# A change to a kernel

A Trainium2 kernel in raw Bass. Each change is traced through the code before it is run; then its result is given, and at the end why.

## The inputs

From the reference program:

~~~python
D_MODEL = 1024
BATCH = 1
SEQ = 512
DEPTH = 2
HEAD_DIM = 64
H_A = D_MODEL // HEAD_DIM
KV_A = 4
G_A = H_A // KV_A
WINDOW_A = 128
BLOCK_A = 128
H_B = D_MODEL // HEAD_DIM
DILATED_GROUPS = ((128, 1), (512, 4), (2048, 16))
N_GROUPS_B = len(DILATED_GROUPS)
BLOCK_B = 64
D_FF = -(-8 * D_MODEL // (3 * 256)) * 256
RMS_EPS = 1e-6
NEG = -1e30
DEPTH_2 = 1
CTX_LEN = 256
GRID_W = 64
H_M = 8
D_HM = 64
W_M = H_M * D_HM
H_R = 8
D_HR = 64
W_R = H_R * D_HR
MIX_W = W_M + W_R
W_LORA = 64
A_LORA = 64
G_LORA = 128
CONV_K = 3
CONV_CH = 2 * W_M + 3 * W_R
SECTION_WIDTHS = (W_M, W_M, W_R, W_R, W_R, W_M, W_M, 4 * H_M, W_LORA, W_LORA, A_LORA, G_LORA)
IN_COLS = sum(SECTION_WIDTHS)
SPLIT_POINTS = tuple(int(v) for v in np.cumsum(SECTION_WIDTHS)[:-1])
CHUNK = 64
N_GROUPS = 4
E_PER_GROUP = 8
N_EXPERTS = N_GROUPS * E_PER_GROUP
TOP_K_IN_GROUP = 2
D_EXPERT = 512
MOE_BLOCK = 256
ALPHA = (2.0 * DEPTH_2) ** 0.25
BETA = (8.0 * DEPTH_2) ** -0.25
DECAY_SCALE = math.exp(-0.5)
def setup_inputs(seed=0):
    out = dict(first_inputs(seed))
    for name, value in second_inputs(seed + 1).items():
        if name != "x":
            out[name + "_2"] = value
    return out
def setup_inputs(seed=0):
    import zlib
    import numpy as np
    out = dict(_drawn_inputs(seed))
    spreads = {}
    factors = {'norm_mix': 3.337,
     'sink_a': 21.344,
     'ctx_2': 3.955,
     'c_ctx_2': 3.542,
     'm_bias_i_2': 14.157,
     'm_bias_f_2': 2.698,
     'm_norm_w_2': 4.641,
     'r_kk_2': 138.409,
     'r_ka_2': 3.158,
     'r_norm_w_2': 4.119,
     'r_norm_b_2': 19.394,
     'ln2_b_2': 2.823,
     'rt_g_b_2': 19.681,
     'rt_e_b_2': 14.563}
    for name, (base, spread) in spreads.items():
        noise = np.random.default_rng([zlib.crc32(name.encode()), seed]).standard_normal(out[name].shape)
        drawn = base * np.exp(spread * noise) if base else spread * noise
        out[name] = jnp.asarray(drawn.astype(out[name].dtype))
    for name, factor in factors.items():
        out[name] = (out[name] * factor).astype(out[name].dtype)
    return out
~~~

## The kernel

This version passes the check below. Parts that the changes do not touch are left out, as marked.

~~~python
import itertools
from contextlib import ExitStack, contextmanager, nullcontext
import numpy as np
import concourse.bass as bass
from concourse import mybir
F32 = mybir.dt.float32
F32R = mybir.dt.float32r
U32 = mybir.dt.uint32
FLAG = mybir.dt.bfloat16
ALU = mybir.AluOpType
ACT = mybir.ActivationFunctionType
AX = mybir.AxisListType
P = 128
D = 1024
DC = D // P
# ... lines 16 to 18 left out
HEADS = 16
D_FF = -(-8 * D // (3 * 256)) * 256
FC = D_FF // P
BLOCKS = 16
UNIT = BLOCKS * P
RING = 4
# ... lines 25 to 30 left out
U_V_B = 3 * DC * DC // BLOCKS
U_QK_B = 3
WARM_UP = 24
class Weights:
    def __init__(self, ring, stream, loaded, used, hi_ready, lo_ready, units):
        self.ring, self.stream, self.loaded, self.used, self.units = ring, stream, loaded, used, units
# ... lines 37 to 42 left out
    def write_hi(self, act, j, i):
        n = self.at + i
        act.wait_ge(self.loaded[n % RING], 16 * (j + (n // RING + 1)))
# ... lines 46 to 48 left out
    def write_hi_by(self, dve, i):
        n = self.at + i
        dve.wait_ge(self.loaded[n % RING], 16 * (n // RING + 1))
# ... lines 52 to 70 left out
    def load(self, sp, n):
        sp.dma_start(self.ring[n % RING][:, :], self.stream[n]).then_inc(self.loaded[n % RING], 16)
    def refill(self, sp, i):
        n = self.at + i
        sp.wait_ge(self.used, n + 1)
        sp.dma_start(self.ring[n % RING][:, :], self.stream[n + RING]).then_inc(self.loaded[n % RING], 16)
    def feed(self, sp, units, ahead=RING, first=0, rounds=0, between=None):
        def one(j, i):
            n = self.at + i
            sp.wait_ge(self.used, j * RING + (n + 1))
            sp.dma_start(self.ring[n % RING][:, :], self.stream[j * RING + (n + RING)]).then_inc(
                self.loaded[n % RING], 16)
        last = max(0, min(units - RING + ahead, self.units - RING - self.at))
        whole = last // RING
        if between is not None:
            for i in range(rounds * RING):
                one(0, i)
            between()
        if whole > 1:
            with sp.Fori(rounds, whole) as j:
                for i in range(RING):
                    one(j, i)
        else:
            whole = 0
        for i in range(max(first, whole * RING), last):
            one(0, i)
def over(eng, count, step, body, least=2):
# ... lines 98 to 108 left out
class Core:
    def __init__(self, nc):
        self.nc, self.retired, self.open, self.kept = nc, [], None, {}
    def semaphores(self, name, names):
        if self.open is not None:
            return self.kept[name]
        fresh = [self.nc.alloc_semaphore(f"{name}_{n}") for n in names]
        if self.retired:
            self.nc.clear_and_free_semaphores(self.retired)
        self.retired = fresh
        return fresh
    @contextmanager
    def joined(self, stages):
        self.kept = {name: [self.nc.alloc_semaphore(f"{name}_{n}") for n in names] for name, names in stages}
# ... lines 123 to 131 left out
class Normed:
    NAMES = ("h_hi_ready", "h_lo_ready", "summed", "mean_ready", "root_ready", "rstd_ready", "turned", "columns_ready")
    def __init__(self, ctx, nc, c, x, h, gain, name, columns=0, fresh=False):
        self.name = name
        self.c, self.x, self.h, self.gain, self.columns, self.fresh = c, x, h, gain, columns, fresh
        self.squares = ctx.enter_context(nc.sbuf_tensor(f"{name}_squares", [P, 2, T], F32)) if fresh else None
        self.before = None
    def names(self):
        return self.NAMES + (Squares.NAMES if self.fresh else ())
    def use(self, semaphores):
        n = len(self.NAMES)
        (self.h_hi_ready, self.h_lo_ready, self.summed, self.mean_ready, self.root_ready, self.rstd_ready, self.turned,
         self.columns_ready) = semaphores[:n]
        if self.fresh:
            self.sq = Squares(self.c, self.x, self.squares, semaphores[n:n + 2])
        return semaphores[len(self.names()):]
    def gain_of(self, k):
        return self.c.cols[:, self.gain + k:self.gain + k + 1]
    def early(self, name, squares):
        self.use(self.c.semaphores(name, self.NAMES))
        self.before = squares
# ... lines 153 to 188 left out
    def mean(self, dve):
        dve.wait_ge(self.summed, 1)
        dve.tensor_scalar(self.c.rstd[:, :], self.c.bank[5], 1.0 / D, EPS, ALU.mult, ALU.add).then_inc(self.mean_ready, 1)
    def tensor(self, pe):
# ... lines 193 to 196 left out
        pe.matmul(self.c.bank[5], self.c.ones[:, :], self.c.squares[:, :], start=True, stop=True).then_inc(self.summed, 1)
# ... lines 198 to 204 left out
class Squares:
    NAMES = ("squared", "added_up")
    def __init__(self, c, x, tmp, semaphores):
        self.c, self.x, self.tmp = c, x, tmp
        self.squared, self.added = semaphores
# ... lines 210 to 223 left out
def ffn_stage(nc, c, w, h, x, name, normed, next_gain=None, ahead=1, rows=(), then=None, stored=None):
    with ExitStack() as ctx:
        def sb(n, shape, dt=F32):
            return ctx.enter_context(nc.sbuf_tensor(f"{name}_{n}", shape, dt))
        hidden = sb("hidden_hi", [P, FC, T], F32R), sb("hidden_lo", [P, FC, T], F32R)
        silu, whole = sb("silu", [P, 2, T]), sb("whole", [P, 2, T])
        squares_of = sb("squares", [P, 2, T])
        zsum = sb("zsum", [P, T]) if next_gain is not None else None
        (squares, added_up, gated, up_ready, z_added, sums_done, gate_done, silu_ready, whole_ready, hidden_hi_ready, hidden_ready, down_done,
         added) = c.semaphores(name, FFN_NAMES)
# ... lines 234 to 238 left out
        with c.block() as block:
# ... lines 240 to 254 left out
            def _(pe):
# ... lines 256 to 289 left out
                if next_gain is not None:
# ... lines 291 to 293 left out
                    pe.matmul(bank[6], c.ones[:, :], c.squares[:, :], start=True, stop=True).then_inc(sums_done, 1)
# ... lines 295 to 358 left out
class ContextNorm:
    NAMES = ("ctx_loaded", "ctx_step", "ctx_var_ready", "ctx_root_ready", "ctx_rstd_ready", "ctx_normed", "ctx_turned", "ctx_placed", "ctx_hi_ready",
             "ctx_lo_ready", "ctx_stored")
    def __init__(self, c, of, room, small, scale, shift, kept):
        self.c, self.of, self.scale, self.shift, self.kept = c, of, scale, shift, kept
        self.rows, self.src, *self.parts = room
        self.parts_of, self.stats, self.rstd = small
    def use(self, semaphores):
        (self.loaded, self.step, self.var_ready, self.root_ready, self.rstd_ready, self.normed, self.turned, self.placed, self.hi_ready,
         self.lo_ready, self.stored) = semaphores
    def load(self, sp):
        for j in range(CTX // P):
            sp.dma_start(self.rows[:, j, :], self.of[:, j, :]).then_inc(self.loaded, 16)
    def store(self, sp):
        sp.wait_ge(self.hi_ready, DC)
        sp.dma_start(self.kept[0], self.parts[0][:, :, :].bitcast(F32)).then_inc(self.stored, 16)
        sp.wait_ge(self.lo_ready, DC)
        sp.dma_start(self.kept[1], self.parts[1][:, :, :].bitcast(F32)).then_inc(self.stored, 16)
    def moments(self, dve):
        dve.wait_ge(self.loaded, 16 * (CTX // P))
# ... lines 379 to 419 left out
def out_stage(nc, c, w, o, parts, x, name, then, kept=None, context=None):
    BANKS = 7 if context else 8
    with ExitStack() as ctx:
        chunk_done, added, o_hi_ready, o_ready, x_back, squared, added_up, parts_read, *more = c.semaphores(name, None)
# ... lines 424 to 430 left out
        with c.block() as block:
            @block.sync
            def _(sp):
                if context:
                    context.load(sp)
                if kept is not None:
                    sp.wait_ge(o_ready, DC)
                    sp.dma_start(x[:, :, :], kept).then_inc(x_back, 16)
# ... lines 439 to 522 left out
def project_a_stage(nc, c, w, h, x, x_of, ident, gain, q, k_, v, scale, constants):
    KVC = 2
    bank = c.bank
    with ExitStack() as ctx:
        normed = Normed(ctx, nc, c, x, h, gain, "proj_a", columns=1, fresh=True)
        fresh = c.semaphores("proj_a", normed.names() + ("chunk_done", "copied", "v_done", "v_copied", "scale_loaded",
                                                        "constants_loaded"))
        chunk_done, copied, v_done, v_copied, scale_loaded, constants_loaded = normed.use(fresh)
        with nc.Block() as block:
            @block.sync
            def _(sp):
# ... lines 534 to 543 left out
                sp.wait_ge(constants_loaded, 16 * len(constants))
# ... lines 545 to 589 left out
            def _(dve):
# ... lines 591 to 604 left out
                        dve.tensor_tensor(k_[:, m_ - DC, :], bank[m_ % 4][:, :], c.rstd[:, :], ALU.mult).then_inc(copied, 1)
                for t in range(TT):
                    if t < TT - 1:
                        dve.wait_ge(v_done, t + 1)
                    else:
                        dve.wait_ge(w.used, w.at + U_QKV_A)
# ... lines 611 to 626 stand in the diff
        act.wait_ge(self.cond_loaded, 16)
        act.activation(room, room, ACT.Silu).then_inc(self.cond_ready, 1)
# ... lines 629 to 658 stand in the diff
        dve.wait_ge(self.summed, len(self.steps))
        dve.wait_ge(self.bias_loaded, 16)
        mod, mod1, both = self.mod, self.mod1, self.both
        step = chain_of(dve, self.step)
        step(dve.tensor_tensor(mod[:, :, 0], mod[:, :, 0], mod[:, :, 1], ALU.add), False)
        step(dve.tensor_tensor(mod1[:, 0:both, 0], mod1[:, 0:both, 0], mod1[:, 0:both, 1], ALU.add))
        step(dve.tensor_tensor(mod[:, :, 0], mod[:, :, 0], self.bias[:, :], ALU.add), False)
        step(dve.tensor_tensor(mod[:, 0:both, 1], mod1[:, 0:both, 0], self.bias[:, 0:both], ALU.add))
        step(dve.tensor_scalar(mod1[:, :, 0], mod[:, :, 0], 1.0, None, ALU.add), False)
        step(dve.tensor_scalar(mod1[:, 0:both, 1], mod[:, 0:both, 1], 1.0, None, ALU.add))
class PairItem:
    def __init__(self, heads, slopes, dist, scores, values, out):
        self.heads, self.slopes, self.dist, self.scores, self.values, self.out = heads, slopes, dist, scores, values, out
        self.keys = dist.shape[-1]
ATTENTION_NAMES = ("scores_done", "biased", "negtop_ready", "sink_shifted", "prob_ready", "sunk_ready", "total_ready", "rden_ready", "prob_scaled",
                   "turned", "probT_ready", "out_done", "out_copied", "pair_chunk_done", "pair_chunk_copied")
def attention_stage(nc, c, w, items, name, sink, project=None, modulation=None, copied=()):
    N = len(items)
    WIDE = max(i.keys for i in items)
    DEEP = 2 if WIDE <= T else 1
# ... lines 679 to 681 left out
    with ExitStack() as ctx:
        def sb(n, shape):
            return ctx.enter_context(nc.sbuf_tensor(f"{name}_{n}", shape, F32))
        prob = sb("prob", [P, SB, 2, WIDE])
        probT = sb("probT", [P, 2, WIDE])
        top, negtop, den, sunk, total, rden = (sb(n, [P, N, 2]) for n in ("top", "negtop", "den", "sunk", "total", "rden"))
        (scores_done, biased, negtop_ready, sink_shifted, prob_ready, sunk_ready, total_ready, rden_ready, prob_scaled,
         turned, probT_ready, out_done, out_copied, pair_chunk_done, pair_chunk_copied) = c.semaphores(name, ATTENTION_NAMES)
        if modulation:
            modulation.place(ctx, nc)
        O = c.bank[6]
        per = project.chunks if project else 0
        pairs = project.pairs if project else 0
        in_pair = N // pairs if pairs else N + 1
        def S(i, half):
            return c.bank[2 * half + i % 2] if DEEP == 2 else c.wide[half]
# ... lines 698 to 719 left out
        with c.block() as block:
# ... lines 721 to 730 left out
            def _(pe):
# ... lines 732 to 772 left out
                for i in range(N + LAG + 1):
                    chunks = chunks_after(i)
                    if i < N:
                        it = items[i]
                        if i >= DEEP:
                            pe.wait_ge(biased, 2 * (i - DEEP) + 2)
# ... lines 779 to 784 left out
                    for chunk in chunks[:-1]:
                        pair_chunk(*chunk)
                    if LAG + 1 <= i:
                        values(i - LAG - 1)
                    for chunk in chunks[-1:]:
                        pair_chunk(*chunk, range(DC // 2))
                    if LAG <= i < N + LAG:
                        transposes(i - LAG, 0)
                    for chunk in chunks[-1:]:
                        pair_chunk(*chunk, range(DC // 2, DC))
# ... lines 795 to 797 left out
            def _(dve):
# ... lines 799 to 805 left out
                    dve.reciprocal(rden[:, i, :], src[:, i, :]).then_inc(rden_ready, 1)
                    dve.wait_ge(rden_ready, i + 1)
                    keys = items[i].keys
                    for half in HALVES:
                        dve.tensor_scalar(prob[:, i % SB, half, 0:keys], prob[:, i % SB, half, 0:keys], rden[:, i, half:half + 1], None,
                                          ALU.mult).then_inc(prob_scaled, 1)
# ... lines 812 to 818 stand in the diff
                for j in range(per):
                    project.copy(dve, w, 0, j, pair_chunk_done, pair_chunk_copied)
                    if j >= 1:
                        sums(2)
                for i in range(N + LAG + 1):
                    if i < N:
# ... lines 825 to 828 left out
                        for half in HALVES:
                            dve.tensor_tensor_reduce(prob[:, i % SB, half, 0:it.keys], S(i, half)[:, 0:it.keys], it.dist, -it.slopes[half],
                                                     -3e38, ALU.add, ALU.max, top[:, i, half:half + 1]).then_inc(biased, 1)
                        dve.wait_ge(biased, 2 * i + 2)
                        dve.tensor_scalar(negtop[:, i, :], top[:, i, :], -1.0, None, ALU.mult).then_inc(negtop_ready, 1)
                        if sink is not None:
                            at = it.heads[0]
# ... lines 836 to 860 stand in the diff
                        modulation.finish(dve)
                    if i == N:
                        w.write_hi_by(dve, project.units if project else 0)
                    if i == N + 1:
                        if project:
                            dve.wait_ge(w.lo_ready, w.split_at(w.at + project.units))
                        w.write_lo(dve, 0, project.units if project else 0)
            @block.scalar
            def _(act):
# ... lines 870 to 873 left out
                def write_hi(n):
                    w.write_hi(act, 0, n)
                    if n >= 2:
                        w.refill(act, n - 2)
                for j in range(0, per, 2):
                    write_hi(j // 2 + 1)
                for i in range(N + LAG):
# ... lines 881 to 889 left out
                    due = [unit_of(*chunk) for chunk in chunks_after(i)]
# ... lines 891 to 908 left out
def attention_a_items(q, k_, v, dist, o):
    items = []
    for m in range(DC):
        heads = [m // 4 * 8 + m % 4 + 4 * half for half in range(2)]
        kvs = [m // 4 * 2 + half for half in range(2)]
        rows = [slice(half * DH, (half + 1) * DH) for half in range(2)]
        for b in range(TT):
            first, last = max(0, b - 1), min(TT, b + 2)
# ... lines 917 to 927 left out
def attention_b_items(qk, v, dist, o):
    items = []
    for m in range(DC):
        heads = [2 * m, 2 * m + 1]
        rows = [slice(half * DH, (half + 1) * DH) for half in range(2)]
        cols = [slice(h * DH, (h + 1) * DH) for h in heads]
        buf = qk[m % 2]
        for r in range(TT):
# ... lines 936 to 943 left out
            items.append(PairItem(heads, [slopes()[h] for h in heads], dist[:, r, :], scores, values,
                                  o[:, m, :].rearrange("p (i r) -> p r i", r=4)[:, r, :]))
    return items
class ProjectB:
    chunks, pairs, units = 6, DC, U_QK_B * DC
    def __init__(self, c, h, qk, scale):
        self.c, self.h, self.qk, self.scale = c, h, qk, scale
# ... lines 951 to 954 left out
    def copy(self, eng, w, pair, j, done, copied):
        n = pair * self.chunks + j
# ... lines 957 to 960 left out
        src, dst, rstd = self.bank_of(pair, j), self.qk[pair % 2][:, j, :], self.c.rstd[:, :]
        if j != 1:
            src, rstd = (v.rearrange("p (i r) -> p r i", r=4) for v in (src, rstd))
            dst = dst.rearrange("p (r i) -> p r i", r=4)
        if j % 2 == 0:
            eng.scalar_tensor_tensor(out=dst, in0=src, scalar=self.scale[:, pair:pair + 1], in1=rstd, op0=ALU.mult, op1=ALU.mult).then_inc(copied, 1)
# ... lines 967 to 973 stand in the diff
        copied_act, copied_dve, dist_loaded, dist_ready, constants_loaded = c.semaphores("v_b", V_B_NAMES)
        def columns(n, t):
            return c.rstd_columns[:, min(n // 2, 1), t:t + 1]
        with c.block() as block:
            @block.sync
            def _(sp):
                sp.wait_ge(x_added, DC)
                sp.dma_start(whole_dist[:, :, :], dist[1]).then_inc(dist_loaded, 16)
# ... lines 982 to 989 stand in the diff
                for n in range(w.split, U_V_B + 1):
                    w.write_lo(pool, 0, n)
            @block.tensor
            def _(pe):
                for n in range(6):
# ... lines 995 to 1016 left out
            def _(act):
                w.write_hi(act, 0, 1)
                normed.root(act)
                modulation.silu(act, cond)
                for n in range(6):
# ... lines 1022 to 1030 left out
                    if n == 2:
                        act.wait_ge(dist_loaded, 16)
                        act.copy(dist[0], whole_dist[:, :, :]).then_inc(dist_ready, 1)
            @block.vector
            def _(dve):
                normed.vector(dve)
                for n in range(6):
                    dve.wait_ge(w.used, w.at + 2 * n + 2)
# ... lines 1039 to 1044 stand in the diff
MC = DM // P
NH = 8
CTX = 256
TA = CTX + T
TAT = TA // P
GRID_W = 64
# ... lines 1051 to 1059 left out
E_GROUPS, E_EACH = 4, 8
# ... lines 1061 to 1065 left out
class Entry:
    NAMES = ("zeroed", "mean_ready", "floor_ready", "power_ready", "power_root_ready", "x_scale_ready", "centered", "squared", "square_summed", "power_turned",
             "var_ready", "var_root_ready", "scale_ready", "scaled", "placed", "h_hi_ready", "h_lo_ready", "x_ready", "loaded", "stored")
    def __init__(self, c, x, kept, h, room, gain, scale, shift, pads, loads):
        self.c, self.x, self.kept, self.h, self.scale, self.shift, self.pads, self.loads = c, x, kept, h, scale, shift, pads, loads
        self.z, self.sq = room[:, 0:DC, :], room[:, DC:DC + 2, :]
        self.mean, self.floor, self.x_scale, self.z_scale = (room[:, DC + 2 + n, :] for n in range(4))
        self.gain = lambda k: c.cols[:, gain + k:gain + k + 1]
    def use(self, semaphores):
        (self.zeroed, self.mean_ready, self.floor_ready, self.power_ready, self.power_root_ready, self.x_scale_ready, self.centered, self.squared,
         self.square_summed, self.power_turned, self.var_ready, self.var_root_ready, self.scale_ready, self.scaled, self.placed, self.h_hi_ready, self.h_lo_ready,
         self.x_ready, self.loaded, self.stored) = semaphores
    def load(self, sp):
        for to, of in self.loads:
            sp.dma_start(to, of).then_inc(self.loaded, 16)
    def store(self, sp):
        sp.wait_ge(self.x_ready, DC)
        sp.dma_start(self.kept, self.x[:, :, :]).then_inc(self.stored, 16)
    def finish(self, sp):
        sp.wait_ge(self.loaded, 16 * len(self.loads))
# ... lines 1086 to 1149 left out
ORDER = ([0, 1, 2, 3, 4, 5], [1, 0, 5, 4, 3, 2])
SIDE = (0, 32)
# ... lines 1152 to 1159 left out
    def step(ins, wait=True):
# ... lines 1161 to 1167 left out
class Gates:
# ... lines 1169 to 1174 left out
        g.bm, g.rows = self.b, (self.low, self.reset, self.m)
    def use(self, semaphores):
        (self.dve_step, self.neg_ready, self.exp_ready, self.ln_ready, self.pre_ready, self.post_ready, self.turned, self.cleared) = semaphores
# ... lines 1178 to 1188 left out
    def begin(self, dve):
        self.step = chain_of(dve, self.dve_step)
        low, b, lf = self.of(self.low), self.of(self.b), self.u.lf[0:GR, :]
        dve.wait_ge(self.cleared, 6)
        self.step(dve.tensor_scalar(low, lf, 0.0, None, ALU.min))
        dve.scalar_tensor_tensor(out=b, in0=low, scalar=2.0, in1=lf, op0=ALU.mult, op1=ALU.subtract).then_inc(self.neg_ready, 1)
# ... lines 1195 to 1209 left out
    def edges(self, dve):
# ... lines 1211 to 1214 left out
        for d in range(2):
            side = slice(SIDE[d], SIDE[d] + NH)
            last = self.m[side, ends[d]]
# ... lines 1218 to 1248 left out
def project_in_stage(nc, c, w, h, u, pads, entry, gates, constants):
    items = PROJECTED
    VALUE_BANKS = [c.bank[n] for n in (6, 7, 0, 1, 2, 3)]
    chunk_done, copied, convolved, v_copied_act, v_copied_dve, silu_done, ones_written, constants_loaded, blank, *rest = c.semaphores(
# ... lines 1253 to 1271 left out
    with nc.Block() as block:
        @block.sync
        def _(sp):
# ... lines 1275 to 1281 left out
            sp.wait_ge(constants_loaded, 16 * len(constants))
# ... lines 1283 to 1292 left out
        def _(pe):
# ... lines 1294 to 1299 left out
            pe.wait_ge(entry.loaded, 16 * len(entry.loads))
# ... lines 1301 to 1335 left out
        def _(act):
# ... lines 1337 to 1343 left out
            act.wait_ge(entry.loaded, 16 * len(entry.loads))
            for n, (kind, m) in enumerate(items):
# ... lines 1346 to 1366 left out
                elif kind == "mixed":
# ... lines 1368 to 1370 left out
                    for dst, at in ((u.li, 0), (u.lf, 64)):
                        for side in SIDE:
                            to, of = slice(side, side + NH), slice(at + side, at + side + NH)
                            act.activation(dst[to, CTX:TA], lat(n)[of, :], ACT.Identity, bias=u.bias[of, :])
                            last = act.activation(dst[to, 0:CTX], con(n)[of, :], ACT.Identity, bias=u.bias[of, :])
                    last.then_inc(copied, 1)
# ... lines 1377 to 1438 left out
def gates_stage(nc, c, u, g, constants):
    cols_copied, spread, spread_copied, constants_loaded = c.semaphores("gates", ("cols_copied", "spread", "spread_copied", "constants_loaded"))
    with nc.Block() as block:
        @block.sync
        def _(sp):
            for to, of in constants:
                sp.dma_start(to, of).then_inc(constants_loaded, 16)
            sp.wait_ge(constants_loaded, 16 * len(constants))
# ... lines 1447 to 1468 left out
def mlstm_stage(nc, c, u, g, hsum):
    with ExitStack() as ctx:
        def sb(n, shape):
            return ctx.enter_context(nc.sbuf_tensor(f"ml_{n}", shape, F32))
# ... lines 1473 to 1479 left out
        (k_turned, k_copied, kw_ready, gain_done, state_step, bm_spread, masked, exp_ready, qk_done, sc_ready, out_done,
         den_step, h_ready, h_added, sq_ready, square_summed, safe_ready) = c.semaphores("ml", (
             "k_turned", "k_copied", "kw_ready", "gain_done", "state_step", "bm_spread", "masked", "exp_ready", "qk_done",
             "sc_ready", "out_done", "den_step", "h_ready", "h_added", "sq_ready", "square_summed", "safe_ready"))
        steps = [(d, p, ORDER[d][p]) for p in range(TAT) for d in range(2)]
# ... lines 1485 to 1491 left out
        with nc.Block() as block:
# ... lines 1493 to 1573 left out
            def _(dve):
# ... lines 1575 to 1577 left out
                def mask(n):
                    d, p, t = steps[n]
                    for q in range(2):
# ... lines 1581 to 1584 left out
                        for e in range(4):
                            row = SIDE[d] + 2 * e + q
# ... lines 1587 to 1648 left out
def rwkv_prepare_stage(nc, c, u, r, f, rates_of, mask_loads, ident, begun):
    N = 2 * MC
    RB = 2
    with ExitStack() as ctx:
        def sb(n, shape):
            return ctx.enter_context(nc.sbuf_tensor(f"rp_{n}", shape, F32))
# ... lines 1655 to 1684 left out
        def sums(i):
            return c.wide[i % 2][:, :].rearrange("p (h x) -> p h x", h=2)[:, :, 0:3 * (P + 2)].rearrange("p h (j t) -> p h j t", t=P + 2)
# ... lines 1687 to 1923 left out
def rwkv_stage(nc, c, r, f, masks, hsum, mixed, mo, room):
    with ExitStack() as ctx:
        def sb(n, shape, dt=F32):
            return ctx.enter_context(nc.sbuf_tensor(f"rw_{n}", shape, dt))
# ... lines 1928 to 1941 left out
        S, S2 = [sb(f"S{d}", [P, MC, DH]) for d in both], [sb(f"S2{d}", [P, MC, DH]) for d in both]
# ... lines 1943 to 1948 left out
        loaded = fresh[0:2], fresh[2:4]
# ... lines 1950 to 1952 left out
        norm_step, var_ready, root_ready, normed, turned, mixed_ready, x_taken, root_inverted = fresh[2 * len(names):]
# ... lines 1954 to 2417 left out
class HeadNorm:
    NAMES = ("hn_heads_ready", "hn_summed", "hn_centered", "hn_squared", "hn_square_summed", "hn_var_ready", "hn_root_ready", "hn_rstd_ready",
             "hn_gain_ready", "hn_spread", "hn_shift_ready", "hn_scaled", "hn_gained", "hn_mixed_ready", "x_back")
    def __init__(self, ctx, nc, c, mixed, g, bonus):
# ... lines 2422 to 2424 left out
        self.rstd = ctx.enter_context(nc.sbuf_tensor("hn_rstd", [P, T], F32))
# ... lines 2426 to 2484 left out
class RowNorm:
    NAMES = ("norm_step", "measured", "root_ready")
# ... lines 2487 to 2491 left out
    def begin(self, dve):
        self.step = chain_of(dve, self.norm_step)
        self.step(dve.memset(self.eps[:, :], LN_EPS))
# ... lines 2495 to 2509 left out
def route_stage(nc, c, w, o, x, kept, g, bonus, rows, hT, consts, loads, route, tokens, tail_loads, tail_loaded, tail_rows, pair_rows, out, places):
    NR = E_GROUPS + EXPERTS
    rt, rt_bias, iota, earlier, pairs = consts
    with ExitStack() as ctx:
        def sb(n, shape, dt=F32):
            return ctx.enter_context(nc.sbuf_tensor(f"rt_{n}", shape, dt))
        L, flags = sb("L", [P, TT, EXPERTS]), sb("flags", [P, 2, P], FLAG)
        normed, h = route.normed, route.tokens
        lg8, top, idx, idxf = sb("lg8", [P, TT, 8]), sb("top", [P, TT, 8]), sb("idx", [P, TT, 8], U32), sb("idxf", [P, 2, TT])
        eg, sums, group = sb("eg", [P, TT, E_GROUPS]), sb("sums", [P, TT, 8]), sb("group", [P, TT])
# ... lines 2520 to 2542 left out
        before, total = counts[:, 0:TT * EXPERTS], counts[:, TT * EXPERTS:]
        logits, SLOTS_AT = c.bank[2][:, 0:TT * NR], c.bank[1][:, 0:2 * P]
        TURN = c.wide[0], c.wide[2]
        with nc.Block() as block:
# ... lines 2547 to 2655 left out
            def _(dve):
# ... lines 2657 to 2704 left out
                dve.tensor_tensor(sums[:, :, 2], top[:, :, 1], top[:, :, 0], ALU.subtract).then_inc(gap_ready, 1)
# ... lines 2706 to 2749 left out
            def _(act):
# ... lines 2751 to 2781 left out
                act.activation(sums[:, :, 3], sums[:, :, 2], ACT.Exp).then_inc(odds_ready, 1)
# ... lines 2783 to 2793 left out
class Tail:
    def __init__(self, sb, route, both, rows, rows_loaded, pair_rows, out, squares, semaphores):
        self.route, self.x, self.both, self.rows, self.rows_loaded, self.pair_rows, self.out = route, route.normed, both, rows, rows_loaded, pair_rows, out
        (*self.loaded, self.grown, self.shared, self.combined, self.summed, self.squared, self.mean_ready, self.root_ready, self.finished, self.placed,
         self.stored) = semaphores
        self.sums, self.neg, self.rstd, self.eps = sb("tail_sums", [P, TT, 2]), sb("tail_neg", [P, TT]), sb("tail_rstd", [P, TT]), sb("tail_eps", [P, 1])
        self.squares = squares
    def sync(self, sp):
        for t in range(TT):
            sp.dma_start(self.both[t], self.pair_rows[2 * P * t:2 * P * (t + 1), :].rearrange("(p n) d -> p n d", n=2)).then_inc(self.loaded[t], 16)
# ... lines 2804 to 2813 left out
    def scalar(self, act):
        def share(t):
            act.wait_ge(self.loaded[t], 16)
# ... lines 2817 to 2831 left out
    def vector(self, dve):
        gate, scale, shift = self.rows
        def combine(t):
            low, high = slice(0, T), slice(T, D)
            first, second, x = self.both[t][:, 0, :], self.both[t][:, 1, :], self.x[:, t, :]
            dve.wait_ge(self.loaded[t], 16)
# ... lines 2838 to 2844 left out
            dve.tensor_tensor_reduce(x[:, high], x[:, high], first[:, high], 1.0, 0.0, ALU.add, ALU.add, self.sums[:, t, 1:2]).then_inc(self.summed, 1)
# ... lines 2846 to 2848 left out
            dve.tensor_tensor_reduce(x[:, low], x[:, low], first[:, low], 1.0, 0.0, ALU.add, ALU.add, self.sums[:, t, 0:1]).then_inc(self.summed, 1)
            dve.wait_ge(self.summed, 2 * t + 2)
            dve.tensor_scalar(self.neg[:, t:t + 1], self.sums[:, t, 0:1], self.sums[:, t, 1:2], -1.0 / D, ALU.add, ALU.mult).then_inc(self.mean_ready, 1)
# ... lines 2852 to 2869 left out
def experts_of(nc, c, w, route, tokens, pair_rows, tail_rows, rows_loaded, out, sb, places, tokens_stored, logits_done, blank_ready, semaphores):
# ... lines 2871 to 2876 left out
    rows, results = route.tokens, at("results", "results", [P, 2, D])
# ... lines 2878 to 2881 left out
    (gathered0, gathered1, gathered2, gathered3, scattered0, scattered1, index_ready, hi_ready, unit_used, x_turned, x_hi_ready, x_ready, silu_ready,
     hidden_ready, h_turned, h_hi_ready, h_ready, low_read, high_read, rounds_ready, slots_ready, *of_tail) = semaphores
# ... lines 2884 to 2890 left out
    def steps(eng, r, step):
# ... lines 2892 to 2897 left out
    def hi(act, e, at):
        n = base + at
        act.wait_ge(w.loaded[n % RING], 24 * e + 16 * (n // RING + 1))
# ... lines 2901 to 2908 left out
    def sync(sp):
        rounds = rounds_of(sp)
        with sp.Fori(0, rounds) as r:
            with sp.Fori(0, ALL // RING - 1) as j:
                for i in range(RING):
                    n = base + i
                    sp.wait_ge(w.used, ALL * r + RING * j + (n + 1))
                    sp.dma_start(w.ring[n % RING][:, :], w.stream[RING * j + (n + RING)]).then_inc(w.loaded[n % RING], 16)
            for i in range(RING):
                n = base + i
                sp.wait_ge(w.used, ALL * r + (n + ALL - RING + 1))
                sp.dma_start(w.ring[n % RING][:, :], w.stream[n]).then_inc(w.loaded[n % RING], 16)
# ... lines 2921 to 3100 left out
def second_block(nc, c, w, a, x, mod, mod1, mod_rows, ctx_parts, out, upto, dump):
    with ExitStack() as block_ctx:
        def sb(n, shape, dt=F32):
            return block_ctx.enter_context(nc.sbuf_tensor(n, shape, dt))
# ... lines 3105 to 3108 left out
        route.normed = nc.alloc_sbuf_tensor_at("y2", [P, TT, D], F32, offset=kept_at)
        route.tokens = nc.alloc_sbuf_tensor_at("tokens_sb", [P, TT, D], F32, offset=kept_at + 4 * DC * T)
        route.slots = nc.alloc_sbuf_tensor_at("slots", [P, 2, P], U32, offset=kept_at + 4 * (DC * T + TT * D))
        tokens, pair_rows = [nc.dram_tensor(n, shape, F32, kind="Internal").ap() for n, shape in (("tokens", [T, D]), ("pair_rows_out", [2 * T, D]))]
        def at(part, which=0, plus=False):
            return lambda k: (mod1 if plus else mod)[:, part * DC + k, which:which + 1]
        with ExitStack() as mixer_ctx:
            def sm(n, shape, dt=F32):
                return mixer_ctx.enter_context(nc.sbuf_tensor(n, shape, dt))
# ... lines 3118 to 3132 left out
            with ExitStack() as in_ctx:
                def si(n, shape, dt=F32):
                    return in_ctx.enter_context(nc.sbuf_tensor(n, shape, dt))
# ... lines 3136 to 3141 left out
                with ExitStack() as m_ctx:
                    def smm(n, shape, dt=F32):
                        return m_ctx.enter_context(nc.sbuf_tensor(n, shape, dt))
# ... lines 3145 to 3149 left out
                    with ExitStack() as p_ctx:
                        def sp_(n, shape, dt=F32):
                            return p_ctx.enter_context(nc.sbuf_tensor(n, shape, dt))
                        sp_("after_v1", [P, 2 * UNIT - TAT * NH * (DH + 1)])
                        room = u.conv[:, :, :].rearrange("p m t -> p (m t)")
                        kept = nc.dram_tensor("x_mixing", [P, DC, T], F32, kind="Internal").ap()
# ... lines 3156 to 3168 left out
                        constants = [(u.pair[:, :, :], a["pair_rows"]), (u.never[:, :, :], a["never"])]
# ... lines 3170 to 3227 left out
def first_block(nc, c, w, a, x, mod, mod1, mod_rows, ctx_parts, upto, dump):
    with ExitStack() as first, ExitStack() as group:
        h = tuple(first.enter_context(nc.sbuf_tensor(n, [P, DC, T], F32R)) for n in ("h_hi", "h_lo"))
        w.hi = [first.enter_context(nc.sbuf_tensor(f"unit_hi{i}", [P, UNIT], F32R)) for i in range(2)]
        c.rstd, c.squares = (first.enter_context(nc.sbuf_tensor(n, [P, T], F32)) for n in ("rstd", "squares"))
        c.rstd_columns = first.enter_context(nc.sbuf_tensor("rstd_columns", [P, 4, TT], F32))
        with ExitStack() as layer:
            def sl(n, shape):
                return layer.enter_context(nc.sbuf_tensor(n, shape, F32))
            q, k_, v, o = sl("q_a", [P, DC, T]), sl("k_a", [P, 2, T]), sl("v_a", [P, TT, 2 * P]), sl("o_a", [P, DC, T])
            dist, sink, scale = sl("dist_a", [P, 3 * P]), sl("sink", [P, HEADS]), sl("q_scale_a", [P, 2 * DC])[:, 0:DC]
            project_a_stage(nc, c, w, h, x, a["x"], a["ident"], COLS["norm_mix0"], q, k_, v, (scale, a["q_scale_a"]),
                            [(dist[:, :], a["dist_a"]), (sink[:, :], a["sink"].partition_broadcast(P))])
            attention_stage(nc, c, w, attention_a_items(q, k_, v, dist, o), "att_a", sink)
            normed = Normed(None, nc, c, x, h, COLS["norm_ffn0"], "ffn0")
            group.enter_context(c.joined([("out_a", OUT_NAMES), ("ada", Modulation.NAMES), ("ffn0_norm", Normed.NAMES), ("ffn0", FFN_NAMES),
                                          ("v_b_norm", Normed.NAMES), ("v_b", V_B_NAMES), ("att_b", ATTENTION_NAMES)]))
            out_stage(nc, c, w, o, h, x, "out_a", normed)
        rows = [(mod_rows[n].rearrange("(k p) -> p k", p=P), source[:, part * DC:(part + 1) * DC, 0])
                for n, source, part in ((GATE1, mod, 2), (SHIFT2, mod, 3), (SCALE2, mod1, 4), (GATE2, mod, 5))]
        cond_kept = nc.dram_tensor("cond_kept", [2, D], F32, kind="Internal").ap()
        of_values = Normed(None, nc, c, x, h, COLS["norm_mix1"], "v_b", columns=2)
        _, x_added = ffn_stage(nc, c, w, h, x, "ffn0", normed, then=of_values)
        modulation = Modulation(nc, c, a["cond_rows"], cond_kept, a["ada"], a["ada_b"], mod, mod1)
        with ExitStack() as layer:
            def sl(n, shape, dt=F32):
                return layer.enter_context(nc.sbuf_tensor(n, shape, dt))
            v_at = -(-nc.sbuf_base // 32) * 32
            v = sl("v_b", [P, 3, TT, D])
            kept, o = nc.dram_tensor("x_kept", [P, DC, T], F32, kind="Internal").ap(), x
# ... lines 3258 to 3264 stand in the diff
            group.enter_context(c.joined([("out_b", OUT_NAMES + ContextNorm.NAMES), ("ffn1_norm", Normed.NAMES), ("ffn1", FFN_NAMES)]))
            room = [nc.alloc_sbuf_tensor_at(n, shape, dt, offset=v_at + 4 * D * 2 * i)[:, :, :]
                    for i, (n, shape, dt) in enumerate((("ctx_tokens", [P, 2, D], F32), ("ctx_scaled", [P, DC, CTX], F32),
                                                        ("ctx_hi", [P, DC, CTX], F32R), ("ctx_lo", [P, DC, CTX], F32R)))]
            small = sl("ctx_parts_of", [P, 2, 2, 6]), sl("ctx_stats", [P, 2, 2]), sl("ctx_rstd", [P, 2])
            context = ContextNorm(c, a["ctx"], room, small, lambda k: mod1[:, DC + k, 1:2], lambda k: mod[:, k, 1:2], ctx_parts)
            out_stage(nc, c, w, o, h, x, "out_b", normed, kept=kept, context=context)
# ... lines 3272 to 3276 left out
def program(nc, a, out, upto=99, dump=None):
    with ExitStack() as ctx:
        def sb(n, shape, dt=F32):
            return ctx.enter_context(nc.sbuf_tensor(n, shape, dt))
# ... lines 3281 to 3296 left out
        w = Weights(ring, a["weights"], [nc.alloc_semaphore(f"loaded{i}") for i in range(RING)],
                    nc.alloc_semaphore("used"), nc.alloc_semaphore("unit_hi_ready"), nc.alloc_semaphore("unit_lo_ready"), units)
# ... lines 3299 to 3309 left out
        mod, mod1 = sb("mod", [P, 6 * DC, 2]), sb("mod1", [P, 6 * DC, 2])
# ... lines 3311 to 3348 left out
def second_block_units(i):
# ... lines 3350 to 3356 left out
    chunks = {"mixed": mixed, "lw": np.concatenate([lw_f, lw_b], 1), "lg": lg, "mo": mo, "conv": w_in[:, :5 * DM]}
# ... lines 3358 to 3391 left out
    before = [i[:, None] < i[None, :], i[:, None] > i[None, :]]
# ... lines 3393 to 3412 left out
def arrays_of(i):
# ... lines 3414 to 3416 left out
    of = lambda name: i[name + "_2"][0].reshape(-1)
# ... lines 3418 to 3426 left out
    constants = mixer_constants()
# ... lines 3428 to 3461 left out
~~~

## The check

Each version is built for the chip and then run in the instruction-level simulator with its race detector on. The run must end, and the outputs must be finite and agree with the reference within bounds. A version can fail by a data race, a semaphore race, a deadlock, NaN or inf, wrong values, a read of memory that it has not written, or a refusal by the build. The simulator fills memory that was never written with NaN and refuses most reads of bytes that still belong to an earlier tile. The race detector takes semaphore waits and drains, with what follows from them, as order. Queue order serves between TensorE's matmuls and transposes, except in the row-tile case below; on another engine it does not order a compute instruction's write after an earlier compute instruction's read, whatever the distance. It also counts as data races, when nothing orders them, two engines on one PSUM bank and 32-partition quadrant, reads included; two matmuls from different row tiles of one tiling mode into one bank and quadrant; and two Pool instructions in which different Q7 cores both read or both write the same 16 partitions, the cores being counted from each operand's start partition. A wait on an engine's compute instruction covers its earlier compute instructions. Most reads of SBUF or PSUM bytes last written under another tensor's name are refused, padding included.

## Change 1, to the kernel above

~~~diff
--- before.py
+++ after.py
@@ -611,16 +611,17 @@
                     dve.tensor_scalar(v[:, t, :], bank[4 + t][:, 0:2 * P], c.rstd_columns[:, 0, t:t + 1], None, ALU.mult).then_inc(v_copied, 1)
     w.end(U_QKV_A)
 class Modulation:
-    NAMES = ("cond_loaded", "cond_ready", "cond_stored", "row_loaded0", "row_loaded1", "bias_loaded", "ada_loaded0", "ada_loaded1", "ada_summed", "mod_step")
-    DEEP, WIDE = 2, D // 2
+    NAMES = ("cond_loaded", "cond_ready", "cond_stored", "row_loaded0", "row_loaded1", "bias_loaded", "ada_loaded0", "ada_loaded1", "ada_summed", "mod_step",
+             "ada_early0", "ada_early1", "ada_early2", "ada_early3", "ada_early4", "ada_early5")
+    DEEP, WIDE, EARLY = 2, D // 2, 6 * DC
     def __init__(self, nc, c, cond, kept, ada, ada_b, mod, mod1):
         self.c, self.cond, self.kept, self.ada, self.ada_b, self.mod, self.mod1 = c, cond, kept, ada, ada_b, mod, mod1
         self.n_out, self.both = 6 * DC, 2 * DC
         self.steps = [(f, m) for f in range(4) for m in range(self.n_out if f < 2 else self.both)]
         self.first = [n for n, (f, m) in enumerate(self.steps) if m == 0]
-        (self.cond_loaded, self.cond_ready, self.cond_stored, *self.row_loaded, self.bias_loaded, self.loaded0, self.loaded1, self.summed,
-         self.step) = c.semaphores("ada", self.NAMES)
-        self.row_loaded, self.loaded = self.row_loaded, (self.loaded0, self.loaded1)
+        (self.cond_loaded, self.cond_ready, self.cond_stored, row_loaded0, row_loaded1, self.bias_loaded, self.loaded0, self.loaded1, self.summed,
+         self.step, *self.early_loaded) = c.semaphores("ada", self.NAMES)
+        self.row_loaded, self.loaded = (row_loaded0, row_loaded1), (self.loaded0, self.loaded1)
     def load_cond(self, sp, room):
         sp.dma_start(room, self.cond).then_inc(self.cond_loaded, 16)
     def silu(self, act, room):
@@ -629,30 +630,48 @@
     def store_cond(self, sp, room):
         sp.wait_ge(self.cond_ready, 1)
         sp.dma_start(self.kept, room).then_inc(self.cond_stored, 16)
+    def row(self, sp, f):
+        sp.dma_start(self.rows[f % 2][:, :], self.kept[f // 2, f % 2 * self.WIDE:(f % 2 + 1) * self.WIDE].partition_broadcast(P)).then_inc(
+            self.row_loaded[f % 2], 16)
+    def begin(self, sp, normed, room):
+        self.rows, self.room = [self.c.squares], room
+        sp.wait_ge(self.cond_stored, 16)
+        sp.wait_ge(normed.summed, 1)
+        self.row(sp, 0)
+    def load_early(self, sp, first, last):
+        deep = len(self.early_loaded)
+        for n in range(first, min(last, self.EARLY)):
+            if n >= deep:
+                sp.wait_ge(self.summed, n - deep + 1)
+            sp.dma_start(self.room[:, n % deep, :], self.ada[n, :, 0:self.WIDE]).then_inc(self.early_loaded[n % deep], 16)
+    def vector_early(self, dve, n):
+        deep = len(self.early_loaded)
+        if n == 0:
+            dve.wait_ge(self.row_loaded[0], 16)
+        dve.wait_ge(self.early_loaded[n % deep], 16 * (n // deep + 1))
+        chunk = self.room[:, n % deep, :]
+        dve.tensor_tensor_reduce(chunk, chunk, self.c.squares[:, :], 1.0, 0.0, ALU.mult, ALU.add, self.mod[:, n, 0:1]).then_inc(self.summed, 1)
     def place(self, ctx, nc):
         def sb(n, shape):
             return ctx.enter_context(nc.sbuf_tensor(f"ada_{n}", shape, F32))
         self.rows = [self.c.squares, sb("row", [P, self.WIDE])]
         self.chunk, self.bias = sb("chunk", [P, self.DEEP, self.WIDE]), sb("bias", [P, self.n_out])
     def load(self, sp):
-        def row(f):
-            sp.dma_start(self.rows[f % 2][:, :], self.kept[f // 2, f % 2 * self.WIDE:(f % 2 + 1) * self.WIDE].partition_broadcast(P)).then_inc(
-                self.row_loaded[f % 2], 16)
-        sp.wait_ge(self.cond_stored, 16)
-        row(0)
-        row(1)
+        self.row(sp, 1)
         sp.dma_start(self.bias[:, :], self.ada_b).then_inc(self.bias_loaded, 16)
         for n, (f, m) in enumerate(self.steps):
-            if n >= self.DEEP:
+            if n < self.EARLY:
+                continue
+            if n >= self.EARLY + self.DEEP:
                 sp.wait_ge(self.summed, n - self.DEEP + 1)
             sp.dma_start(self.chunk[:, n % self.DEEP, :], self.ada[m, :, f % 2 * self.WIDE:(f % 2 + 1) * self.WIDE]).then_inc(self.loaded[n % self.DEEP], 16)
             if f in (1, 2) and m == self.DEEP:
-                row(f + 1)
+                self.row(sp, f + 1)
     def vector(self, dve, n):
         f, m = self.steps[n]
         if m == 0:
             dve.wait_ge(self.row_loaded[f % 2], 16 * (f // 2 + 1))
-        dve.wait_ge(self.loaded[n % self.DEEP], 16 * (n // self.DEEP + 1))
+        dve.wait_ge(self.loaded[n % self.DEEP], 16 * ((n - self.EARLY) // self.DEEP + 1))
         chunk, to = self.chunk[:, n % self.DEEP, :], (self.mod if f < 2 else self.mod1)
         dve.tensor_tensor_reduce(chunk, chunk, self.rows[f % 2][:, :], 1.0, 0.0, ALU.mult, ALU.add, to[:, m, f % 2:f % 2 + 1]).then_inc(self.summed, 1)
     def finish(self, dve):
@@ -812,7 +831,7 @@
                 def copy_out(i):
                     dve.wait_ge(out_done, i + 1)
                     dve.tensor_copy(items[i].out, O[:, 0:P]).then_inc(out_copied, 1)
-                summed = iter(range(len(modulation.steps) if modulation else 0))
+                summed = iter(range(modulation.EARLY, len(modulation.steps)) if modulation else ())
                 def sums(count):
                     for n in itertools.islice(summed, count):
                         modulation.vector(dve, n)
@@ -836,25 +855,18 @@
                             dve.tensor_tensor(sunk[:, i, :], sink[:, at:it.heads[1] + 1:it.heads[1] - at], top[:, i, :],
                                               ALU.subtract).then_inc(sink_shifted, 1)
                     chunks = chunks_after(i)
-                    if chunks:
-                        sums(1)
                     out_first = len(PT(i, 1)) == 2
                     if i >= LAG + 1 and out_first:
                         copy_out(i - LAG - 1)
                     if 0 <= i - LAG + 1 < N:
                         scale_of(i - LAG + 1)
-                    if len(chunks) == 1:
-                        sums(1)
                     for chunk in chunks[:-1]:
                         project.copy(dve, w, *chunk, pair_chunk_done, pair_chunk_copied)
-                        sums(2)
+                        sums(1)
                     if i >= LAG + 1 and not out_first:
                         copy_out(i - LAG - 1)
-                    if chunks:
-                        sums(1)
                     for chunk in chunks[-1:]:
                         project.copy(dve, w, *chunk, pair_chunk_done, pair_chunk_copied)
-                    if len(chunks) == 2:
                         sums(2)
                     if modulation and i == N - 2:
                         assert next(summed, None) is None
@@ -967,7 +979,7 @@
         else:
             eng.tensor_tensor(dst, src, rstd, ALU.mult).then_inc(copied, 1)
 V_B_NAMES = ("copied_act", "copied_dve", "dist_loaded", "dist_ready", "constants_loaded")
-def values_b_stage(nc, c, w, h, x, v, dist, constants, normed, x_added, modulation):
+def values_b_stage(nc, c, w, h, x, v, dist, constants, normed, x_added, modulation, room):
     with ExitStack() as ctx:
         whole_dist = ctx.enter_context(nc.sbuf_tensor("whole_dist", [P, TT, WIDE_B], F32))
         cond = ctx.enter_context(nc.sbuf_tensor("cond", [2, D], F32))[:, :]
@@ -982,8 +994,14 @@
                 for to, of in constants:
                     sp.dma_start(to, of).then_inc(constants_loaded, 16)
                 modulation.load_cond(sp, cond)
-                w.feed(sp, U_V_B)
+                w.feed(sp, 1)
                 modulation.store_cond(sp, cond)
+                w.feed(sp, 2, first=1)
+                modulation.begin(sp, normed, room)
+                modulation.load_early(sp, 0, 6)
+                for n in range(2, U_V_B):
+                    w.feed(sp, n + 1, first=n)
+                    modulation.load_early(sp, 6 + 5 * (n - 2), 6 + 5 * (n - 1))
                 sp.wait_ge(constants_loaded, 16 * len(constants))
             @block.gpsimd
             def _(pool):
@@ -1039,6 +1057,8 @@
                     for t in range(2, 4):
                         dve.tensor_scalar(v[:, n // 2, t, n % 2 * T:(n % 2 + 1) * T], c.bank[n % 2 * 4 + t][:, :], columns(n, t), None,
                                           ALU.mult).then_inc(copied_dve, 1)
+                    for k in range(10 * n, min(10 * (n + 1), modulation.EARLY)):
+                        modulation.vector_early(dve, k)
     w.end(U_V_B, 1)
     return copied_act, copied_dve
 DM = 512
@@ -3258,7 +3278,7 @@
             qk = [sl(f"qk{i}", [P, 6, T]) for i in range(2)]
             dist, scale = sl("dist_b", [P, TT, WIDE_B], mybir.dt.bfloat16), sl("q_scale_b", [P, 2 * DC])[:, 0:DC]
             copied = values_b_stage(nc, c, w, h, x, v, (dist[:, :, :], a["dist_b"]), [(scale, a["q_scale_b"]), (kept, x[:, :, :])], of_values, x_added,
-                                    modulation)
+                                    modulation, qk[1])
             attention_stage(nc, c, w, attention_b_items(qk, v, dist, o), "att_b", None, ProjectB(c, h, qk, scale), modulation=modulation, copied=copied)
             group.close()
             normed = Normed(None, nc, c, x, h, COLS["norm_ffn1"], "ffn1")
~~~

### Trace

1. Hunks in order.
- `Modulation`: six semaphores `ada_early0..5`; `EARLY = 6 * DC` = 48; the row semaphores are unpacked by name.
- New `row`, `begin`, `load_early`, `vector_early`: the row goes to `c.squares`, chunks go to `room[:, n % 6, :]`, results to `mod[:, n, 0:1]`.
- `load` and `vector`: the first 48 steps are skipped, and the thresholds of `loaded` are rebased by 48.
- Attention DVE: `summed` iterates 48..127, with fewer `sums` calls.
- `values_b_stage`: new `room`; `w.feed(sp, U_V_B)` is split into twelve calls interleaved with early loads.
- DVE there runs ten early reductions per n. The caller passes `qk[1]`.

2. Step list. `steps` holds 48 (f=0), 48 (f=1), 16 and 16, so 128, and the late part holds 80. `vector_early` writes `self.mod[:, n, 0:1]`; for f=0, m=n, that is the target `vector` used. The DVE loop gives k = 0..9, 10..19, ..., 40..47 for n = 0..4 and none for n = 5, so all 48 are covered.

3. Does the attention loop use exactly 80? The prologue has `per` = 6, so j = 1..5 gives 10. Each later pair has 6 chunks over 4 items. `chunks[:-1]` gives one sum each and `chunks[-1:]` gives two, so a 2,2,1,1 split gives 6 + 4 = 10. Seven pairs give 70, and 80 in total. The body of `chunks_after` is left out; the removed branches for lengths 1 and 2 fit that split. `assert next(summed, None) is None` then holds on that reading.

4. Late loads. For n = 48 and 49 no wait is made, and `chunk` slots 0 and 1 are unused by early work. n = 50 waits `summed` >= 49, so step 48 has finished with slot 0. The consumer of 48 waits `16 * (0 // 2 + 1)` = 16, and that of 50 waits 32. The counts match. `row(2)` overwrites `c.squares` at n = 50, after `summed` >= 49, which covers the 48 early readers. `row(3)` comes at n = 98 after `summed` >= 97, past the last f=1 step (95).

5. The early ring. Load n = 6 waits `summed` >= 1, which frees slot 0. The DVE waits `16 * (n // 6 + 1)`: n = 0 gives 16, n = 6 gives 32, n = 47 (slot 5) gives 128, and that slot takes eight loads. One semaphore per slot with a consumer wait between loads keeps the increments apart, as the Trainium skill's "DMA: Bandwidth & Descriptors" asks of slots in flight.

6. Could SP and DVE block each other? At stream index n, SP needs `summed` up to 5(n-1). For n = 4 this is 15, reached inside DVE n = 1, whose gate is `used` >= at + 4. Chunks 0..15 have been loaded by the time SP waits for that. DVE n = 1 needs chunk 19, issued at SP n = 4 after `used` >= at + 5, and that needs PE work whose banks ScalarE and the DVE evict, the DVE before its early sums. No cycle shows.

7. `c.squares` as row 0. `begin` waits `normed.summed` >= 1, incremented by the matmul that reads `c.squares`, so that reader is past. `cond_stored` is also waited there, so the DRAM row is written. `qk[1]` has shape [P, 6, T] and T = 512 = WIDE, so it fits. Pair 1's copies into it are on DVE after `dve.wait_ge(biased, 2 * i + 2)`, a wait on a later DVE instruction than the early reductions, which covers them.

8. The split feed. Are twelve calls equal to one? `U_V_B` = 3·8·8/16 = 12. In `feed`, with `ahead` = 4, `last` = `units` (the stream's end being far off), and `whole = last // RING`.
- `feed(sp, 1)`: last 1, whole 0, loop `range(0, 1)`, issuing i = 0.
- `feed(sp, 2, first=1)`: issues i = 1.
- n = 2: units 3, issues i = 2. n = 3: units 4, whole = 1, not above 1, so it is set to 0; issues i = 3. n = 6: units 7, whole = 1, issues i = 6.

9. n = 7: units 8, last 8, whole = 2. Now `if whole > 1:` is true, and `with sp.Fori(rounds, whole) as j:` runs with `rounds` = 0, j = 0 and 1, i = 0..3. `first` = 7 is not consulted in that branch; it enters only `range(max(first, whole * RING), last)` = range(8, 8), which is empty. So eight refills are issued, 0..7, of which 0..6 were already made. Does any wait hold them back? `sp.wait_ge(self.used, j * RING + (n + 1))` at j = 0, i = 0 asks for at + 1, long since passed.

10. What the first repeated DMA touches, with slots relative to at. It writes stream[at + 4] into slot 0. Slot 0 was last given stream[at + 8], issued at SP n = 4 after `used` >= at + 5. SP's newest facts are `used` >= at + 7 and, from `load_early(26, 31)`, `summed` >= 25. That sum lies in DVE n = 2, gated by `used` >= at + 6. Neither orders anything after the reader of unit at + 8, the `write_hi` path gated by `self.loaded[n % RING]`. Hence the repeated write is unordered with the read of unit at + 8.

11. The same DMA adds 16 to `loaded[0]`, so a wait for unit at + 12 can be met by the wrong increment: a semaphore race as well. n = 8..11 each repeat the eight again (units 9..12, whole 2 or 3; at units 12 the Fori alone gives twelve). Wrong weights could follow too, but later.

12. Weighing. The ring overwrite happens on every schedule: SP always issues eight refills at n = 7 without waiting for the slots' current units. The unordered write to the ring meets the slot's reader as soon as it is issued; the mixed increments matter through the waits on `loaded`. Finite wrong values rank behind both. The forecast is a data race on the weight ring, with a semaphore race on `loaded` as the close alternative.

Verdict before the run: it fails with a data race (chance of passing: 4 in 100).

### Result

The version failed with a data race.

~~~text
RaceCondition: Single-core race (core 0)
WRITE(ring3) without proper synchronization with prior op WRITE(ring_lo3_52) which is Pool instruction #53, but this WRITE is only synchronized with Pool instructions through #51. The current op is SDMA packets on HWDGE queue of SP (qSPDynamicHW) engines 0,1,2,3,4,5,6,7,8,9,10,11,12,13,14,15 (#104 on engine 0).
Prior Instruction I-4401 :  PL TensorTensor wait:S[unit_hi_ready]>=52 out=[dt.float32r@ring_lo3_52_set:[[2048, 128], [1, 2048]]] in=[dt.float32@ring3_set:[[2048, 128], [1, 2048]], dt.float32@unit_hi1_set:[[2048, 128], [1, 2048]]] op=AluOpType.subtract  update:S[unit_lo_ready]++1
Current Instruction I-4124 :  SP DMACopy out=[dt.float32@ring3_set:[[2048, 128], [1, 2048]], R64[SP_bcreg0_lo:SP_bcreg0_hi]] in=[dt.float32@in_weights_set:R[SP_tmp_4122][[2048, 128], [1, 2048]], R64[SP_bcreg0_lo:SP_bcreg0_hi]] queue=qSPDynamicHW mode=Copy oob_is_err=True cce_op=AluOpType.bypass single_packet=False ant_dge_precooked=True  update:S[loaded3]+=16
~~~

## Trying a fix

Step 9 found it: the repeated `Fori` refills. The current I-4124, register-addressed SP `DMACopy` 104, writes `ring3`; prior I-4401, Pool 53, writes `ring_lo3_52`, while SP knows Pool only through 51. The loop needs one refill per `n`; `refill` supplies it and leaves other `feed` callers alone.

~~~diff
--- before.py
+++ after.py
@@ -1001,5 +1001,5 @@
                 modulation.load_early(sp, 0, 6)
                 for n in range(2, U_V_B):
-                    w.feed(sp, n + 1, first=n)
+                    w.refill(sp, n)
                     modulation.load_early(sp, 6 + 5 * (n - 2), 6 + 5 * (n - 1))
                 sp.wait_ge(constants_loaded, 16 * len(constants))
~~~

`refill` waits `used` >= at + n + 1 and loads unit at + n + 4 once, exactly as `one(0, n)` did. With the first two `feed` calls, that makes refills 0 to 11 once each and restores the counts of `loaded`. No space or semaphore is added. The remaining risk is a fault in the later early loads or in the attention stage, which the first run never reached; the recounted waits there hold, so passing is likely. Chance of passing: 84 in 100.

The patched version passed the check.

The run confirms the cause: with one `refill` per `n` the check passes; the patched version was not run on a chip. The patch cures the fault, adds no surplus order, and keeps the interleaved early loads. It gives up only the stream-end cap of `feed`, likely idle here. `feed` itself still ignores `first` in its Fori; making that branch start at `first` would be another mend, and no run tested it.

## Why change 1 failed

The deciding rule comes from the code: in a call that continues an earlier one, `first` must bound every refill that is issued, and `feed` applies it in the unrolled tail alone. The missing order comes from the message. Before the change a single `w.feed(sp, U_V_B)` issued each refill once, after its own `used` wait, so each slot's last reader was past. A chip would be harmed as well, since an already used unit lands on a live slot and surplus 16s reach `loaded`; not run.

The trace in hindsight. The forecast was right. Step 9 decided it, and its arithmetic holds on recount. Step 10's figures also hold: `used` >= at + 7, `summed` >= 25, unit at + 8 in the slot. It names the `write_hi` reader as the unordered party; the message names the Pool split of a ring slot, which the step omits.

One phrase in step 12 overcounts: seven of the eight refills are repeats whose waits have passed, while refill 7 is new and waits for `used` >= at + 8, as the original did. Step 3 rested on the unseen `chunks_after`, and step 8 took the stream's end to be far off. The patched version supports step 3's count of 80 through its assert, and the check found no fault in what steps 4 to 7 cover. Step 11's second fault, extra increments on `loaded`, is absent from the patched version, where each refill is issued once.

To carry over. When one call of a loop-emitting helper is split into many with growing bounds, run each call by hand and check that its start argument governs every branch, above all at the size where a hardware loop replaces the unrolled tail.
